# A change to a kernel

A Trainium2 kernel in raw Bass. Each change is traced through the code before it is run; then its result is given, and at the end why.

## The inputs

From the reference program:

~~~python
D_MODEL = 2048
BATCH = 1
SEQ = 512
DEPTH = 1
PLE_DIM = 256
D_CONV = D_MODEL // 2
CONV_K = 3
D_REC = D_MODEL // 2
HG_HEAD_DIM = 128
HG_HEADS = D_REC // HG_HEAD_DIM
HG_VDIM = D_REC // HG_HEADS
CHUNK = 64
EPS = 1e-6
LB_FLOOR = 1e-30
IN_SPLITS = [D_CONV, D_CONV, D_CONV, D_CONV,
             D_REC, D_REC, D_REC, D_REC,
             D_MODEL, D_MODEL]
IN_COLS = sum(IN_SPLITS)
ATTN_WIDTH = D_MODEL // 2
HEAD_DIM_ATTN = 128
N_HEADS_ATTN = ATTN_WIDTH // HEAD_DIM_ATTN
DILATION_PATTERNS = ((128, 1), (512, 4), (2048, 16))
RET_WIDTH = D_MODEL // 2
N_HEADS_RET = 4
RET_V_DIM = RET_WIDTH // N_HEADS_RET
RET_QK_DIM = RET_V_DIM // 2
RET_CHUNK = 128
MIX_WIDTH = ATTN_WIDTH + RET_WIDTH
IN_SPLIT_SIZES = (ATTN_WIDTH, ATTN_WIDTH, ATTN_WIDTH, ATTN_WIDTH,
                  N_HEADS_RET * RET_QK_DIM, N_HEADS_RET * RET_QK_DIM, RET_WIDTH, RET_WIDTH)
IN_PROJ_WIDTH = sum(IN_SPLIT_SIZES)
NORM_EPS = 1e-6
MASK_VALUE = -1e30
_drawn_inputs = setup_inputs
def setup_inputs(seed=0):
    out = dict(first_inputs(seed))
    for name, value in second_inputs(seed + 1).items():
        if name != "x":
            out[name + "_2"] = value
    return out
def setup_inputs(seed=0):
    import zlib
    import numpy as np
    out = dict(_drawn_inputs(seed))
    spreads = {}
    factors = {'norm_mix_g': 3.964,
     'hg_norm_g': 8.0,
     'ple_norm_g': 8.0,
     'final_norm_g': 2.703,
     'norm_gain_2': 8.0,
     'b_ada_2': 3.572,
     'final_gain_2': 2.844}
    for name, (base, spread) in spreads.items():
        noise = np.random.default_rng([zlib.crc32(name.encode()), seed]).standard_normal(out[name].shape)
        drawn = base * np.exp(spread * noise) if base else spread * noise
        out[name] = __import__('jax').numpy.asarray(drawn.astype(out[name].dtype))
    for name, factor in factors.items():
        out[name] = (out[name] * factor).astype(out[name].dtype)
    return out
~~~

## The kernel

This version passes the check below. Parts that the changes do not touch are left out, as marked.

~~~python
from collections import deque
import numpy as np
import concourse.bass as bass
from concourse import mybir
F32 = mybir.dt.float32
F32R = mybir.dt.float32r
F16 = mybir.dt.float16
U16 = mybir.dt.uint16
ALU = mybir.AluOpType
ACT = mybir.ActivationFunctionType
S = 512
D = 2048
EPS = 1e-6
# ... lines 14 to 29 left out
class Signal:
    def __init__(self, nc, name, by=1):
        self.sem, self.by, self.n, self.at = nc.alloc_semaphore(name), by, 0, {}
    def step(self, *events):
        self.n += self.by
        for e in events:
            assert e not in self.at, e
            self.at[e] = self.n
        return self.by
# ... lines 39 to 41 left out
    def wait_ge(self, signal, value):
        if self.met.get(signal, 0) < value:
            self.e.wait_ge(signal.sem, value)
            self.met[signal] = value
# ... lines 46 to 79 left out
def idle(n):
    for _ in range(n):
        yield
class Turns:
    def __init__(self):
        self.chores, self.specials, self.pace, self.owed = deque(), deque(), 1.0, 0.0
# ... lines 86 to 149 left out
EARLY, LATE = slice(0, 384), slice(384, 512)
# ... lines 151 to 164 left out
def build(nc, xT, pT, vec, logits, cst, masks, ident, w_in, w_a, w_b, w_o, w_gate, w_proj,
# ... lines 166 to 168 left out
    T, A, V, G, Y = (Engine(e) for e in (nc.tensor, nc.scalar, nc.vector, nc.gpsimd, nc.sync))
    base = 16512
    def sb(name, shape, dt, at):
        return nc.alloc_sbuf_tensor_at(name, [128] + shape, dt, offset=base + at)
# ... lines 173 to 179 left out
    ONES = ONES_R[:, :].bitcast(F32)
# ... lines 181 to 183 left out
    VV = sb("V", [NVEC], F32, C0 + 3072)
# ... lines 185 to 187 left out
    W0 = C0 + 3680 + 4 * NVEC
# ... lines 189 to 202 left out
    def vcol(name, j):
        a, w = VEC[name]
        assert j < w
        return VV[:, a + j:a + j + 1]
# ... lines 207 to 209 left out
    bank = [nc.alloc_psum_tensor(f"bank{i}", [128, 512], F32) for i in range(8)]
    dense = Signal(nc, "dense_matmuls")
    side = Signal(nc, "side_matmuls")
# ... lines 213 to 225 left out
    stored = Signal(nc, "out_stored", 16)
# ... lines 227 to 232 left out
    turned = [Signal(nc, f"probabilities_turned{u}", 16) for u in range(2)]
    age = list(range(8))
    held = {b: None for b in range(8)}
    banks = {}
# ... lines 237 to 243 left out
    def special_bank(key, by, event):
        b = take(1, NDENSE, 8)[0]
        banks[key] = b
        was, held[b] = held[b], (by, event)
        return bank[b], was
# ... lines 249 to 251 left out
    def pe_dense(name, xh, xl, ready, swap=False, kmap=None, fed=False, cols=slice(0, 512)):
        nk = NK[name]
        mine = take(4, 0, NDENSE)
        banks[name] = mine
# ... lines 256 to 258 left out
        for k in range(nk):
# ... lines 260 to 267 left out
            for q, i, parts in work:
# ... lines 269 to 277 left out
                for j in parts:
# ... lines 279 to 289 left out
                    ins = nc.tensor.matmul(bank[b][:, cols], l, r[:, cols], start=first, stop=final)
                    done = [(name, i)] * (j == 2 and q == nk - 1)
                    done += [("unit", n)] * (j == 2 and k % 2 == 1 and (q, i) == work[-1][:2])
                    if done:
                        ins.then_inc(dense.sem, dense.step(*done))
# ... lines 295 to 363 left out
    def load_unit():
# ... lines 365 to 367 left out
        if m >= NRAW:
            Y.wait_ge(lo, (yield lo, m - NRAW))
            if 0 <= m - NRAW - FIRST["qr", 0] < 8:
                Y.wait_ge(dve, (yield dve, ("bq", 2 * (m - NRAW - FIRST["qr", 0]) + 1)))
# ... lines 372 to 382 left out
    def ones_sum(out, src, event=None, start=True, stop=True):
        ins = nc.tensor.matmul(out[:, :], ONES, src, start=start, stop=stop)
        if event:
            ins.then_inc(side.sem, side.step(event))
# ... lines 387 to 390 left out
    def rsqrt_act(key, m, y):
        A.use(LNEXP)
        A.wait_ge(dve, (yield dve, (key, "m")))
        nc.scalar.activation(y, m, ACT.Ln).then_inc(act.sem, act.step((key, "ln")))
        A.wait_ge(act, (yield act, (key, "ln")))
        nc.scalar.activation(y, y, ACT.Exp, scale=-0.5).then_inc(act.sem, act.step((key, "y")))
# ... lines 397 to 399 left out
    def mean_dve(key, scale, m, eps=EPS):
        V.wait_ge(side, (yield side, (key, "sum")))
# ... lines 402 to 426 left out
    VN = sb("VN", [4, 512], F32, W0 + 24576)
# ... lines 428 to 435 left out
    AT = sb("AT", [512], F32, W0 + 86272)
    KT = sb("KT", [3, 128], F32, W0 + 88320)
    ST = sb("ST", [3, 128], F32, W0 + 89856)
# ... lines 439 to 441 left out
    ATD = AT[:, :].rearrange("p (c x) -> p c x", x=128)
    CH = [slice(128 * c, 128 * c + 128) for c in range(4)]
# ... lines 444 to 516 left out
    def norm0_pe():
        b, was = special_bank("r0", dve, ("r0", "m"))
# ... lines 519 to 523 left out
    def bound_act():
# ... lines 525 to 528 left out
        nc.scalar.activation(L1P, OML, ACT.Ln).then_inc(act.sem, act.step("lb_l1p"))
        A.wait_ge(dve, (yield dve, "lb_scaled"))
        nc.scalar.activation(A8, T8, ACT.Ln).then_inc(act.sem, act.step("lb_ln"))
# ... lines 532 to 553 left out
    def forget_act(half):
# ... lines 555 to 583 left out
        for i in range(4):
            A.wait_ge(act, (yield act, ("f_exp", half, i)))
            nc.scalar.activation(FT[i], FT[i], ACT.Ln, bias=1.0).then_inc(act.sem, act.step(("f_ln", half, i)))
# ... lines 587 to 609 left out
    def forget_dve(half):
# ... lines 611 to 617 left out
        for i in range(4):
            V.wait_ge(dense, (yield dense, (("fl", half), i)))
# ... lines 620 to 653 left out
    QUERIES = XX[:, 1]
    BEFORE_END, AFTER_START = slice(0, 384), slice(128, 512)
    def late(t, lev):
        h = 1 << (lev - 1)
        return t.rearrange("p (n x) -> p n x", x=2 * h)[:, :, h:]
    def hgrn_pe(i, hh):
        half = hh // 4
        kk, q = KK[:, i], Q[:, i]
        def product_bank(levels):
            b, was = special_bank(("prod", hh, levels[0]), dve, ("take", hh, levels[-1]))
            for lev in levels:
                banks["prod", hh, lev] = banks["prod", hh, levels[0]]
            if was:
                T.wait_ge(was[0], (yield was))
# ... lines 668 to 678 left out
        def within_tiles(lev, b, at):
            h = 1 << (lev - 1)
            T.wait_ge(dve, (yield dve, ("xl", hh, lev)))
            for n in range(16):
# ... lines 683 to 685 left out
                ins = nc.tensor.matmul(b[y:y + 32, c].rearrange("p (n x) -> p n x", x=h), t,
# ... lines 687 to 695 left out
        def across_halves(b):
            T.wait_ge(dve, (yield dve, ("xl", hh, 7)))
            x = level_rows(7)
            for n in range(8):
                c, p = n // 2, n % 2
                ins = tile_product(b, 64 * (c % 2) + 32 * p, 64 + 64 * (c // 2),
                                   x[:, 64 * n - 32 * p:64 * n - 32 * p + 32], x[:, 128 * c + 64:128 * c + 128])
            return ins
        def chunk_sums(b):
# ... lines 705 to 708 left out
            for c in range(3):
                ins = nc.tensor.matmul(b[:, CH[c]], KT[:, c], VN[:, c, 128 * i:128 * i + 128], start=True, stop=True)
            ins.then_inc(side.sem, side.step(("sums", hh)))
# ... lines 712 to 716 left out
        ins = yield from within_tiles(3, b, 256)
        ins.then_inc(side.sem, side.step(("prod", hh, 3)))
# ... lines 719 to 725 left out
        ins = yield from across_halves(b)
        ins.then_inc(side.sem, side.step(("prod", hh, 7)))
        yield
        yield from idle(3)
        b, was = special_bank(("sums", hh), dve, ("state", hh, 2))
        T.wait_ge(was[0], (yield was))
# ... lines 732 to 734 left out
        b, was = special_bank(("av", hh), dve, ("scaled", hh))
        T.wait_ge(was[0], (yield was))
# ... lines 737 to 739 left out
        for c in range(4):
            ins = nc.tensor.matmul(b[:, CH[c]], AT[:, CH[c]], VN[:, c, 128 * i:128 * i + 128],
                                   start=True, stop=c == 0)
            if c:
                ins = nc.tensor.matmul(b[:, CH[c]], QUERIES[:, CH[c]], ST[:, c - 1], start=False, stop=True)
            if c == 3:
                ins.then_inc(side.sem, side.step(("av", hh)))
# ... lines 747 to 799 left out
    def hgrn_dve(i, hh):
        half = hh // 4
        lf, kk, q, r = LF[:, i], KK[:, i], Q[:, i], RR[:, :]
        def take_diagonal():
# ... lines 804 to 810 left out
            for y in range(0, 128, 32):
# ... lines 812 to 814 left out
                ins = nc.vector.copy_predicated(ATD[rows, :, rows], msk, src)
            ins.then_inc(dve.sem, dve.step(("take", hh, 0)))
        def take_pairs():
# ... lines 818 to 820 left out
            for y in range(0, 128, 32):
# ... lines 822 to 824 left out
                ins = nc.vector.copy_predicated(ATD[rows, :, y + 1:y + 32:2], msk, src)
            ins.then_inc(dve.sem, dve.step(("take", hh, 1)))
# ... lines 827 to 835 left out
        def take_across(lev):
# ... lines 837 to 840 left out
            for odd in range(2):
                for p in range(2):
# ... lines 843 to 848 left out
                    ins = nc.vector.tensor_copy(dst, src)
            ins.then_inc(dve.sem, dve.step(("take", hh, lev)))
        for lev in range(1, 8):
# ... lines 852 to 869 left out
            else:
                X = level_rows(lev)
# ... lines 872 to 930 left out
        nc.vector.tensor_reduce(NO[:, 0], EE[:, 0].rearrange("p (c d) -> p c d", c=4), mybir.AxisListType.X, ALU.add
                                ).then_inc(dve.sem, dve.step((("hn", hh), "sum")))
        V.wait_ge(dve, (yield dve, (("hn", hh), "sum")))
# ... lines 934 to 962 left out
    def hgrn_sp(hh):
        yield from idle(7)
        yield from turn_keys(Y, nc.sync, hh, keys_turned, BLOCKS[:8])
        yield
        yield from idle(8)
        yield from turn_head(Y, nc.sync, hh, o_turned, BLOCKS[:8])
# ... lines 969 to 977 left out
    def conv_dve(half):
        for i in range(4):
            j = 4 * half + i
            V.wait_ge(ev_d, (yield ev_d, (("xa", half), i)))
            nc.vector.tensor_scalar(YA[:, j], CGB[:, i, 0:512], vcol("conv", j), None, ALU.mult
                                    ).then_inc(dve.sem, dve.step(("conv0", j)))
            V.wait_ge(dve, (yield dve, ("conv0", j)))
            nc.vector.scalar_tensor_tensor(out=YA[:, j], in0=CGB[:, i, 1:513], scalar=vcol("conv", 8 + j),
# ... lines 986 to 989 left out
            nc.vector.scalar_tensor_tensor(out=YA[:, j], in0=CGB[:, i, 2:514], scalar=vcol("conv", 16 + j),
# ... lines 991 to 994 left out
    def silu_act(name, tmp):
        for i in range(4):
            A.wait_ge(dense, (yield dense, (name, i)))
# ... lines 998 to 1004 left out
    def silu_dve(name, dst, ready=()):
        for i in range(4):
# ... lines 1007 to 1010 left out
            if name[0] == "og":
# ... lines 1012 to 1014 left out
                nc.vector.scalar_tensor_tensor(out=dst[i], in0=dst[i], scalar=vcol("hg_g", j), in1=TMP[:, i % 2],
# ... lines 1016 to 1043 left out
    def ada_sp():
        Y.wait_ge(xlo, (yield xlo, ("ya", 7)))
        Y.wait_ge(dve, (yield dve, ("silu", ("og", 1), 3)))
# ... lines 1047 to 1050 left out
        for n in range(192):
            q, t = divmod(n, 48)
            if n + 3 < 192:
                Y.wait_ge(dve, (yield dve, ("ada", n)))
# ... lines 1055 to 1106 left out
    BQ = sb("BQ", [512], F32, W0 + 98688)
# ... lines 1108 to 1113 left out
    def load_xt(i):
        Y.wait_ge(xlo, (yield xlo, ("m", 4 * i + 3)))
        nc.sync.dma_start(XT[:, 4 * i:4 * i + 4], xv[:, 4 * i:4 * i + 4]
                          ).then_inc(ld[f"xt{i}"].sem, ld[f"xt{i}"].step(0))
    def feed_g_act():
        for k in range(16):
            A.wait_ge(dve, (yield dve, ("gn", k)))
            A.wait_ge(dense, (yield dense, (("wo", 3), 3)))
            nc.scalar.activation(XH[:, k], GT[:, k % 4], ACT.Copy, scale=vcol("ple_g", k)
                                 ).then_inc(xhi.sem, xhi.step(("g", k)))
            yield
    def feed_g_dve():
        for k in range(17):
            if k < 16:
                V.wait_ge(dve, (yield dve, ("r_ple", "r")))
                if k < 4:
                    V.wait_ge(side, (yield side, ("r_ple", "sum")))
# ... lines 1131 to 1135 left out
            if k > 0:
                V.wait_ge(xhi, (yield xhi, ("g", k - 1)))
                nc.vector.scalar_tensor_tensor(
                    out=XL[:, k - 1], in0=GT[:, (k - 1) % 4], scalar=vcol("ple_g", k - 1),
# ... lines 1140 to 1142 left out
    def feed_xg_act():
        A.wait_ge(dve, (yield dve, "gf"))
        for k in range(16):
            A.wait_ge(dve, (yield dve, ("x2", k)))
            A.wait_ge(dense, (yield dense, ("unit", FIRST["gate", 3] + k // 2)))
            nc.scalar.activation(XH[:, k], X1[:, k], ACT.Copy, scale=GF[:, k:k + 1]
# ... lines 1149 to 1158 left out
    def feed_h2_act():
        A.wait_ge(dve, (yield dve, "mod"))
        for k in range(16):
            A.wait_ge(dve, (yield dve, ("h2n", k)))
            A.wait_ge(dense, (yield dense, ("unit", FIRST["qr", 0] + k // 2)))
            nc.scalar.activation(XH[:, k], GT[:, k % 4], ACT.Identity, bias=MOD[:, k:k + 1]
# ... lines 1165 to 1194 left out
    def spill_dve():
        V.wait_ge(dve, (yield dve, ("r_1", "r")))
        V.wait_ge(pool, (yield pool, ("acc2", 11)))
        for k in range(16):
            V.wait_ge(dve, (yield dve, ("h2n", min(k + 1, 15))))
            nc.vector.scalar_tensor_tensor(out=X1[:, k], in0=X1[:, k], scalar=vcol("fin_g", k), in1=R1,
                                           op0=ALU.mult, op1=ALU.mult).then_inc(dve.sem, dve.step(("x3", k)))
            yield
    def spill_sp():
        for k in range(16):
            if k % 4 == 3:
                Y.wait_ge(dve, (yield dve, ("x3", k)))
                nc.sync.dma_start(x3_dram[:, k - 3:k + 1], X1[:, k - 3:k + 1]
                                  ).then_inc(spilled.sem, spilled.step(k))
            if k == 15:
                Y.wait_ge(dve, (yield dve, "mod"))
# ... lines 1211 to 1214 left out
    YY = sb("Y", [16, 512], F32, W0 + 32768)
# ... lines 1216 to 1224 left out
    KR = [sb("KR0", [4, 512], F32R, W0 + 16384), sb("KR1", [4, 512], F32R, W0)]
    VAR = [sb("VR0", [4, 512], F32R, W0 + 24576), sb("VR1", [4, 512], F32R, W0 + 8192)]
    TR = sb("TR", [4, 512], F32R, W0 + 81408)
# ... lines 1228 to 1287 left out
    def retention_pe(r, left):
        for c in range(4):
            if c == 0:
                yield
            b, was = special_bank(("rs", r, c), dve, ("rp", r, c))
            T.wait_ge(was[0], (yield was))
# ... lines 1294 to 1299 left out
        for u in range(2):
            b, was = special_bank(("rv", r, u), act, ("ry", r, u))
            T.wait_ge(was[0], (yield was))
            T.wait_ge(act, (yield act, ("rvh", r, u)))
            T.wait_ge(dve, (yield dve, ("rvl", r, u)))
            for c in range(4):
                T.wait_ge(act, (yield act, ("rph", r, c)))
                T.wait_ge(dve, (yield dve, ("rpl", r, c)))
                ins = three(b[:, :], TR[:, 2 + u, 128 * c:128 * c + 128],
                            VR[:, c, 256 * r + 128 * u:256 * r + 128 * u + 128],
                            prob_high("r", r)[:, c], PL2[:, c], start=c == 0, stop=c == 3)
                if c == 3:
                    ins.then_inc(side.sem, side.step(("rv", r, u)))
            yield
        yield
        b, was = special_bank(("rn", r), dve, (("rn", r), "m"))
        T.wait_ge(was[0], (yield was))
        T.wait_ge(act, (yield act, ("rsqh", r)))
        T.wait_ge(dve, (yield dve, ("rsql", r)))
        ones_sum2(b, TQ[:, 1], TQ[:, 0], (("rn", r), "sum"))
# ... lines 1320 to 1322 left out
    def retention_act(r, left):
# ... lines 1324 to 1331 left out
        nc.scalar.activation(TB[:, :], CT[:, 0], ACT.Exp, scale=LG[:, r:r + 1]
                             ).then_inc(act.sem, act.step(("rex", r)))
        nc.scalar.activation(TP, CT[:, 1], ACT.Exp, scale=LG[:, 4 + r:5 + r]
# ... lines 1335 to 1347 left out
        for u in range(2):
# ... lines 1349 to 1353 left out
            nc.scalar.activation(TN[:, u], YY[:, 8 + 2 * r + u], ACT.Square
# ... lines 1355 to 1415 left out
    def attention_pe(h, left):
        half, j = h // 4, h % 4
        def scores(i):
            b, was = special_bank(("as", h, i), dve, ("amax", h, i))
            T.wait_ge(was[0], (yield was))
# ... lines 1421 to 1432 left out
        yield from idle(4)
    def values_pe(h):
        half, j = h // 4, h % 4
        b, was = special_bank(("av", 8 + h), act, ("ay", h))
        T.wait_ge(was[0], (yield was))
# ... lines 1438 to 1441 left out
        for c in range(4):
            ins = three(b[:, :], KR[half][:, j, 128 * c:128 * c + 128],
                        VAR[half][:, c, 128 * j:128 * j + 128], prob_high("h", h)[:, c], PL2[:, c],
                        start=c == 0, stop=c == 3)
            if c == 3:
                ins.then_inc(side.sem, side.step(("ao", h)))
    def last_values_pe(left):
        yield from idle(3)
# ... lines 1450 to 1452 left out
    def attention_act(h, left):
        def soft(i):
# ... lines 1455 to 1457 left out
            nc.scalar.activation(PP[:, i % 2], PP[:, i % 2], ACT.Exp, bias=st[:, 1:2]
# ... lines 1459 to 1462 left out
        for i in range(4):
# ... lines 1464 to 1475 left out
            nc.scalar.activation(PP[:, i % 2], PP[:, i % 2], ACT.Copy, scale=st[:, 3:4]
# ... lines 1477 to 1485 left out
        yield from idle(2)
    def turned_act(h, u):
        A.wait_ge(turned[u], (yield turned[u], (h, u)))
# ... lines 1489 to 1499 left out
    def last_values_act(left):
        yield from turned_act(7, 1)
        yield from idle(4)
# ... lines 1503 to 1505 left out
    def attention_dve(h, left):
# ... lines 1507 to 1528 left out
        def turn(i):
            u = i // 2
            V.wait_ge(act, (yield act, ("an", h, i)))
            if h:
                V.wait_ge(turned[u], (yield turned[u], (h - 1, u)))
# ... lines 1534 to 1588 left out
    def attention_sp(h):
        for u in range(2):
            yield from idle(3 if u else 5)
            Y.wait_ge(dve, (yield dve, ("atr", h, 2 * u)))
            Y.wait_ge(dve, (yield dve, ("atr", h, 2 * u + 1)))
            Y.wait_ge(side, (yield side, ("ao", h - 1) if h else ("rv", 3, 1)))
            for sj in range(4):
                for ti in range(4):
                    nc.sync.dma_start(PTQ[32 * sj:32 * sj + 32, ti:16:4, 64 * u:64 * u + 64],
                                      ZT[h // 4][u][32 * ti:32 * ti + 32, sj:16:4].rearrange("p c t x -> p c (t x)")
                                      ).then_inc(turned[u].sem, turned[u].step(*([(h, u)] if sj == ti == 3 else [])))
            yield
        yield from idle(2)
    TZ = sb("TZ", [4, 512], F32, W0 + 81408)
    X3 = sb("X3", [16, 512], F32, W0)
    A2 = sb("A2", [512], F32, W0 + 73728)
# ... lines 1605 to 1612 stand in the diff
    def y_made(k):
        return (dve, ("y", k)) if k >= 8 else (act, ("ay", k))
    def z_rest_dve(zb):
        for i in range(4):
            V.wait_ge(act, (yield act, ("zsig", zb + i)))
            V.wait_ge(ev_d, (yield ev_d, (("z", zb), i)))
# ... lines 1619 to 1621 left out
    def feed_y_act():
        for k in KORDER:
            A.wait_ge(dve, (yield dve, ("gated", k)))
            A.wait_ge(dense, (yield dense, ("unit", FIRST["z", 4] + k // 2)))
# ... lines 1626 to 1634 left out
    def pe():
        shared[0] = True
        turns = pe_turns
# ... lines 1638 to 1657 left out
        turns.specials.append(idle(8))
# ... lines 1659 to 1663 left out
        for g in range(4):
            yield from pe_dense(("gb", g), XH, XL, "h")
            if g == 3:
# ... lines 1667 to 1669 left out
                turns.specials.append(idle(16))
# ... lines 1671 to 1673 left out
        for g in range(4):
            yield from pe_dense(("proj", g), PH, PL, "p")
            if g == 0:
                b, was = special_bank("r_ple", dve, ("r_ple", "m"))
                T.wait_ge(was[0], (yield was))
                T.wait_ge(pool, (yield pool, ("acc1", 15)))
                ones_sum(b, AC[:, 0], ("r_ple", "sum"))
                turns.specials.append(idle(16))
# ... lines 1682 to 1707 left out
            if zb == 4:
                yield from turns.finish(turns.specials)
        shared[0] = True
        for b in (7, 6):
            age.remove(b)
            age.insert(2, b)
# ... lines 1714 to 1720 stand in the diff
    def second_norm_pe():
        yield from idle(5)
        keys = ("r_12", "r_1", "bias")
        taken = [special_bank(key, dve, "bias" if key == "bias" else (key, "m")) for key in keys]
        for n, key in enumerate(keys):
            age.remove(banks[key])
            age.insert(n, banks[key])
        for n, key in enumerate(keys[:2]):
            b, was = taken[n]
            T.wait_ge(was[0], (yield was))
            T.wait_ge(dve, (yield dve, ("acc2", 15, 0)))
            T.wait_ge(dve, (yield dve, "acc12"))
            ones_sum(b, AC[:, 1 - n], (key, "sum"))
        yield
        yield from idle(8)
        b, was = taken[2]
        T.wait_ge(was[0], (yield was))
        T.wait_ge(dve, (yield dve, ("bq", 15)))
        for i in range(4):
            t = slice(128 * i, 128 * i + 128)
            ins = nc.tensor.matmul(b[:, t], BQ[:, t], ONES, start=True, stop=True)
        ins.then_inc(side.sem, side.step("bias"))
        yield
    def late_dense_pe():
        b, was = special_bank("late", dve, ("o1", 3))
        T.wait_ge(was[0], (yield was))
        for q in range(16):
            kk, m = KORDER[q], FIRST["out", 3] + q // 2
            wh, wl = high_of(m)[:, q % 2], low_of(m)[:, q % 2]
# ... lines 1750 to 1757 stand in the diff
        T.wait_ge(was[0], (yield was))
        T.wait_ge(dve, (yield dve, "acc3_15"))
        nc.tensor.matmul(b[:, EARLY], ONES, A2[:, EARLY], start=True, stop=True
                         ).then_inc(side.sem, side.step(("r_out", "sum")))
        T.wait_ge(ld["x3_3"], (yield ld["x3_3"], 0))
        T.wait_ge(ld["idn"], (yield ld["idn"], 0))
        for i in range(4):
            nc.tensor.matmul(bank[banks["late"]][:, CH[i]], X3[:, 12 + i, LATE], IDN[:, :], start=False, stop=False)
        b, was = special_bank("c_out", dve, "e0")
        T.wait_ge(was[0], (yield was))
        T.wait_ge(pool, (yield pool, ("acc3", 11)))
        nc.tensor.matmul(b[:, 0:1], A2[:, LATE], ONES[:, 0:1], start=True, stop=True
                         ).then_inc(side.sem, side.step("c_out"))
    def late_norm_pe():
# ... lines 1772 to 1778 stand in the diff
            ins.then_inc(side.sem, side.step(("turned", g)))
    def act_program():
        turns = act_turns
        A.use(LNEXP)
        nc.scalar.dma_start(VV[:, :], vec).then_inc(ld["vec"].sem, ld["vec"].step(0))
# ... lines 1784 to 1786 left out
        for half in range(2):
# ... lines 1788 to 1795 left out
            for i in range(4):
                A.wait_ge(dense, (yield dense, (("q", half), i)))
# ... lines 1798 to 1805 left out
            for i in range(4):
                A.wait_ge(dense, (yield dense, (("iv", half), i)))
# ... lines 1808 to 1812 left out
            for i in range(4):
                A.wait_ge(dense, (yield dense, (("cg", half), i)))
# ... lines 1815 to 1827 left out
        for g in range(4):
# ... lines 1829 to 1832 left out
            for i in range(4):
                A.wait_ge(dense, (yield dense, (("ga", g), i)))
# ... lines 1835 to 1839 left out
        o_feed = Feed(split_act("o", YH, O, O_MADE, (dense, (("wa", 3), 3))))
        for g in range(4):
# ... lines 1842 to 1844 left out
            for i in range(4):
                A.wait_ge(dense, (yield dense, (("gb", g), i)))
# ... lines 1847 to 1853 left out
            if g == 3:
                yield from turns.finish(turns.specials)
                turns.pace = 1.0
                m_feed = Feed(split_act("m", XH, M, M_MADE, (dense, (("gb", 3), 3))))
# ... lines 1858 to 1860 left out
        for g in range(4):
            yield from act_dense(("wo", g), None if g else m_feed)
            if g == 0:
                A.wait_ge(ld["p"], (yield ld["p"], 0))
                A.wait_ge(xlo, (yield xlo, ("o", 7)))
                A.wait_ge(dense, (yield dense, (("wb", 3), 3)))
                for k in range(2):
                    nc.scalar.copy(PH[:, k], PR[:, k]).then_inc(xhi.sem, xhi.step(("p", k)))
            for i in range(4):
# ... lines 1870 to 1880 left out
                nc.scalar.activation(dst, X1[:, j], ACT.Square).then_inc(act.sem, act.step(("sq1", j)))
        for g in range(4):
            yield from act_dense(("proj", g))
            for i in range(4):
                j = 4 * g + i
                A.wait_ge(dense, (yield dense, (("proj", g), i)))
# ... lines 1887 to 1892 left out
        for g in range(4):
            if g == 3:
                turns.specials.append(idle(2))
                turns.specials.append(rows_of(xg_feed["act"], 12))
            yield from act_dense(("gate", g), g_feed["act"])
            for i in range(4):
                A.wait_ge(dense, (yield dense, (("gate", g), i)))
# ... lines 1900 to 1911 left out
            for i in range(4):
                A.wait_ge(dve, (yield dve, ("x2", 12 + i)))
                for u in range(2):
                    if i > 1:
                        A.wait_ge(dve, (yield dve, ("acc2", 10 + i, u)))
                    nc.scalar.activation(SQ2[:, 2 + 2 * u + i % 2], X1[:, 12 + i], ACT.Square,
                                         scale=vcol("fin_g", 12 + i) if u else 1.0
# ... lines 1919 to 1922 left out
        A.wait_ge(dve, (yield dve, "bias"))
        for i in range(4):
            A.wait_ge(ev_d, (yield ev_d, (("qr", 0), i)))
            nc.scalar.activation(YY[:, 8 + 2 * i], YY[:, 8 + 2 * i], ACT.Identity, bias=BV[:, i:i + 1]
                                 ).then_inc(act.sem, act.step(("q_r", i)))
        yield from act_dense(("kr", 0), h2_feed["act"])
        for i in range(4):
            A.wait_ge(dense, (yield dense, (("kr", 0), i)))
            nc.scalar.activation(YY[:, 9 + 2 * i], bank[banks["kr", 0][i]][:, :], ACT.Copy, scale=SCALE
# ... lines 1932 to 1936 left out
        nc.scalar.activation(L8, L8, ACT.Exp, scale=-1.0).then_inc(act.sem, act.step("lg1"))
        A.wait_ge(act, (yield act, "lg1"))
        nc.scalar.activation(L8, L8, ACT.Ln, bias=1.0).then_inc(act.sem, act.step("lg2"))
        for half in range(2):
            yield from act_dense(("vr", half))
            A.wait_ge(spilled, (yield spilled, 15))
            for i in range(4):
                A.wait_ge(dense, (yield dense, (("vr", half), i)))
# ... lines 1945 to 1950 left out
        for half in range(2):
            K, Vt = (KB, VB) if half else (KA0, VA0)
            yield from act_dense(("qa", half))
            for i in range(4):
                A.wait_ge(dense, (yield dense, (("qa", half), i)))
                nc.scalar.activation(YY[:, 4 * half + i], bank[banks["qa", half][i]][:, :], ACT.Copy, scale=SCALE
# ... lines 1957 to 1959 left out
            for name, dst in (("ka", K), ("va", Vt)):
                yield from act_dense((name, half))
                A.wait_ge(side, (yield side, ("rv", 3 if half else 1, 1)))
                for i in range(4):
                    if half and name == "va" and i == 2:
                        A.wait_ge(turned[1], (yield turned[1], (3, 1)))
                    A.wait_ge(dense, (yield dense, ((name, half), i)))
# ... lines 1967 to 1971 left out
        for zb in ZBASE:
            if zb == 4:
                turns.chores.append(idle(5))
# ... lines 1975 to 1983 left out
            for i in range(4):
                A.wait_ge(dense, (yield dense, (("z", zb), i)))
# ... lines 1986 to 1990 left out
            if zb != 4:
                turns.chores.append(idle(4))
        for g in range(3):
# ... lines 1994 to 1997 left out
            for i in range(4):
# ... lines 1999 to 2002 left out
                nc.scalar.activation(G2[:, i] if j else A2[:, :], X3[:, j], ACT.Square
                                     ).then_inc(act.sem, act.step(("sq3", j)))
                A.wait_ge(act, (yield act, ("sq3", j)))
                nc.scalar.activation(X3[:, j], X3[:, j], ACT.Copy, scale=vcol("fg2", j)
# ... lines 2007 to 2009 left out
        for i in range(4):
            A.wait_ge(ev_d, (yield ev_d, (("out", 3), i)))
            A.wait_ge(pool, (yield pool, ("acc3", 8 + i)))
            nc.scalar.activation(G2[:, i, EARLY], X3[:, 12 + i, EARLY], ACT.Square
# ... lines 2014 to 2016 left out
    def squares_act(g):
        for j in range(4 * g, 4 * g + 4):
            A.wait_ge(dve, (yield dve, ("x2", j)))
            for u in range(2):
                scale = vcol("fin_g", j) if u else 1.0
                if j == 0:
                    A.wait_ge(side, (yield side, ("r_ple", "sum")))
                    dst = AC[:, u]
                else:
                    A.wait_ge(dense, (yield dense, (("proj", 3), 3)))
                    if j > 1:
                        A.wait_ge(pool, (yield pool, ("acc2u", u, j - 1)))
                    dst = SQ2[:, u]
                nc.scalar.activation(dst, X1[:, j], ACT.Square, scale=scale
                                     ).then_inc(act.sem, act.step(("sq2u", u, j)))
# ... lines 2032 to 2054 stand in the diff
    def root_steps(key, m, y, t):
        V.wait_ge(act, (yield act, (key, "y")))
        nc.vector.tensor_tensor(t, y, y, ALU.mult).then_inc(dve.sem, dve.step((key, "t0")))
        V.wait_ge(dve, (yield dve, (key, "t0")))
        nc.vector.scalar_tensor_tensor(out=t, in0=t, scalar=-0.5, in1=m, op0=ALU.mult, op1=ALU.mult
                                       ).then_inc(dve.sem, dve.step((key, "t")))
# ... lines 2061 to 2064 left out
    def last_norms_dve():
        V.wait_ge(pool, (yield pool, ("acc3h", 1)))
        for j in (14, 15):
            V.wait_ge(act, (yield act, ("sq3", j)))
            if j == 15:
                V.wait_ge(dve, (yield dve, "acc3_14"))
# ... lines 2071 to 2116 stand in the diff
        yield from idle(2)
        for n in (14, 16):
            yield from xg_feed["act"].upto(n)
            yield
        yield from idle(2)
        yield from rsqrt_act("r_12", NN[:, 0], R12)
# ... lines 2123 to 2127 left out
    def second_norm_dve():
# ... lines 2129 to 2141 left out
        nc.vector.scalar_tensor_tensor(out=AC[:, 1], in0=AC[:, 0], scalar=EPS, in1=AC[:, 1], op0=ALU.mult, op1=ALU.add
# ... lines 2143 to 2146 left out
        yield from idle(2)
        yield from mean_dve("r_12", 1.0 / D, NN[:, 0], eps=EPS * EPS)
        yield from mean_dve("r_1", 1.0 / D, AC[:, 0])
# ... lines 2150 to 2156 left out
        V.wait_ge(side, (yield side, "bias"))
        nc.vector.tensor_copy(BV, bank[banks["bias"]][:, :].rearrange("p (i t) -> p i t", i=4)[:, :, 0]
                              ).then_inc(dve.sem, dve.step("bias"))
        yield
    def dve_program():
        turns = dve_turns
# ... lines 2163 to 2165 left out
        turns.specials.append(start_part("dve", bound_dve(),
                                         rsqrt_dve("r0", 1.0 / D, SC[:, 3], R0[:, :], SC[:, 4])))
        yield from dve_dense(("fl", 0), raw_feed["dve"], 1)
        yield from turns.finish(turns.specials)
        for half in range(2):
# ... lines 2171 to 2187 left out
            for i in range(4):
                V.wait_ge(dense, (yield dense, (("xa", half), i)))
# ... lines 2190 to 2197 left out
            for i in range(4):
                j = 4 * half + i
                V.wait_ge(dense, (yield dense, (("bg", half), i)))
# ... lines 2201 to 2212 left out
        for g in range(4):
# ... lines 2214 to 2218 left out
            for i in range(4):
                V.wait_ge(dense, (yield dense, (("wa", g), i)))
# ... lines 2221 to 2224 left out
        for g in range(4):
# ... lines 2226 to 2234 left out
            for i in range(4):
                j = 4 * g + i
                V.wait_ge(dense, (yield dense, (("wb", g), i)))
# ... lines 2238 to 2244 left out
        for g in range(4):
# ... lines 2246 to 2251 left out
            for i in range(4):
                j = 4 * g + i
                V.wait_ge(dense, (yield dense, (("wo", g), i)))
# ... lines 2255 to 2257 left out
        for g in range(4):
            yield from dve_dense(("proj", g))
            if g == 0:
                yield from rsqrt_dve("r_ple", 1.0 / D, NN[:, 0], NN[:, 1], NN[:, 2])
# ... lines 2262 to 2268 left out
        for g in range(4):
            if g == 3:
                turns.specials.append(idle(2))
# ... lines 2272 to 2288 left out
        for i in range(4):
            V.wait_ge(dense, (yield dense, (("qr", 0), i)))
            nc.vector.tensor_tensor(YY[:, 8 + 2 * i], bank[banks["qr", 0][i]][:, :], R12, ALU.mult
                                    ).then_inc(ev_d.sem, ev_d.step((("qr", 0), i)))
        turns.specials.append(idle(4))
# ... lines 2294 to 2314 left out
        for zb in ZBASE:
            if zb == 4:
                turns.chores.append(idle(5))
# ... lines 2318 to 2333 left out
        for g in range(4):
            yield from dve_dense(("out", g), y_feed["dve"])
            for i in range(4):
                j = 4 * g + i
                V.wait_ge(dense, (yield dense, (("out", g), i)))
                V.wait_ge(ld[f"x3_{g}"], (yield ld[f"x3_{g}"], 0))
                if g < 3:
                    ins = nc.vector.scalar_tensor_tensor(
                        out=X3[:, j], in0=bank[banks["out", g][i]][:, :], scalar=MOD[:, 32 + j:33 + j],
                        in1=X3[:, j], op0=ALU.mult, op1=ALU.add)
                else:
                    ins = nc.vector.tensor_tensor(X3[:, j, EARLY], X3[:, j, EARLY], bank[banks["out", g][i]][:, EARLY],
                                                  ALU.add)
                ins.then_inc(ev_d.sem, ev_d.step((("out", g), i)))
        yield from turns.finish(turns.specials)
        yield from to_end(last_norms_dve())
    def pool_program():
        G.wait_ge(dense, (yield dense, (("fl", 0), 3)))
# ... lines 2352 to 2377 left out
        G.wait_ge(spilled, (yield spilled, 15))
        G.wait_ge(xlo, (yield xlo, ("h2", 15)))
        nc.gpsimd.dma_start(CT[:, :, :], cst[:, 0:2 * TOEP].rearrange("p (a b) -> p a b", a=2)
                            ).then_inc(ld["cst"].sem, ld["cst"].step("first"))
        nc.gpsimd.dma_start(CM[:, :, :], cst[:, 2 * TOEP:].rearrange("p (a b) -> p a b", a=3)
# ... lines 2383 to 2389 stand in the diff
        for i in range(2):
            G.wait_ge(act, (yield act, ("sq3", 12 + i)))
            G.wait_ge(pool, (yield pool, ("acc3h", i - 1) if i else ("acc3", 11)))
            nc.gpsimd.tensor_tensor(A2[:, EARLY], A2[:, EARLY], G2[:, i, EARLY], ALU.add
                                    ).then_inc(pool.sem, pool.step(("acc3h", i)))
    def sp():
        turns = sp_turns
# ... lines 2397 to 2424 left out
        turns.specials.append(idle(8))
# ... lines 2426 to 2437 left out
        Y.wait_ge(dense, (yield dense, (("wb", 3), 3)))
        yield from load_xt(0)
        yield from load_xt(1)
        def load_rest():
            yield from idle(5)
            yield from load_xt(2)
            yield from idle(4)
# ... lines 2445 to 2448 left out
        Y.wait_ge(xlo, (yield xlo, ("o", 7)))
# ... lines 2450 to 2457 left out
        turns.specials.append(idle(6))
# ... lines 2459 to 2470 left out
        Y.wait_ge(side, (yield side, ("ao", 7)))
        Y.wait_ge(spilled, (yield spilled, 15))
        for i in range(4):
            nc.sync.dma_start(X3[:, 4 * i:4 * i + 4], x3_dram[:, 4 * i:4 * i + 4]
                              ).then_inc(ld[f"x3_{i}"].sem, ld[f"x3_{i}"].step(0))
        Y.wait_ge(gate_row, (yield gate_row, 0))
# ... lines 2477 to 2484 left out
        Y.wait_ge(stored, stored.n)
        Y.wait_ge(spilled, spilled.n)
    write_out({"pe": pe(), "act": act_program(), "dve": dve_program(), "pool": pool_program(), "sp": sp()})
    assert made == {"hi": len(UNITS), "lo": len(UNITS), "load": len(UNITS)}, made
def constants():
    d = np.arange(TOEP)[None, :] - 384 - np.arange(128)[:, None]
    n = abs(d)
    count = (n <= 64).astype(int) + ((n <= 256) & (n % 4 == 0)) + ((n <= 1024) & (n % 16 == 0))
    cst = np.concatenate([np.maximum(d, 0), np.maximum(-d, 0), d >= 0, d <= 0, count], 1).astype(np.float16)
    s, t = np.arange(128)[:, None], np.arange(128)[None, :]
# ... lines 2495 to 2498 left out
    return cst, np.concatenate(masks, 1).astype(np.uint16), np.eye(128, dtype=np.float32)
def kernel(**inputs):
    import concourse.bacc as bacc
    from concourse.bass_utils import run_bass_kernel_spmd
    i = {k: np.asarray(v) for k, v in inputs.items()}
    def cols(v):
        return np.ascontiguousarray(v.reshape(-1, 128).T)
    vec = np.concatenate([cols(i[n]) for n in (
        "norm_mix_g", "conv_w", "lb_param", "hg_norm_g", "ple_norm_g", "final_norm_g",
        "norm_gain_2", "b_ada_2", "final_gain_2")], 1)
    logits = np.concatenate([i["ret_decay_logit_f_2"].reshape(1, 4), i["ret_decay_logit_b_2"].reshape(1, 4)], 1)
    cst, masks, ident = constants()
    arrays = {
        "xT": np.ascontiguousarray(i["x"][0].T), "pT": np.ascontiguousarray(i["p"][0, 0].T),
        "vec": vec, "logits": logits, "cst": cst, "masks": masks, "ident": ident,
        "w_in": i["w_in"][0], "w_a": i["w_a_out"][0], "w_b": i["w_b_out"][0], "w_o": i["w_o"][0],
        "w_gate": i["w_ple_gate"][0], "w_proj": i["w_ple_proj"][0], "w_ada": i["w_ada_2"][0].reshape(4, 512, 48, 128).transpose(0, 2, 3, 1).reshape(192, 128, 512),
        "crow": i["c_2"].reshape(1, D), "fg2row": i["final_gain_2"][1536:].reshape(1, 512),
        "w_in2": i["w_in_2"][0], "w_out2": i["w_out_2"][0],
    }
    arrays = {f"in_{k}": np.ascontiguousarray(v) for k, v in arrays.items()}
    nc = bacc.Bacc("TRN2", target_bir_lowering=False, num_devices=1)
    args = {k[3:]: nc.dram_tensor(k, v.shape, mybir.dt.from_np(v.dtype), kind="ExternalInput").ap()
            for k, v in arrays.items()}
    out = nc.dram_tensor("out", (S * D,), F32, kind="ExternalOutput").ap()
# ... lines 2524 to 2527 stand in the diff
~~~

## The check

Each version is built for the chip and then run in the instruction-level simulator with its race detector on. The run must end, and the outputs must be finite and agree with the reference within bounds. A version can fail by a data race, a semaphore race, a deadlock, NaN or inf, wrong values, a read of memory that it has not written, or a refusal by the build. The simulator fills memory that was never written with NaN and refuses most reads of bytes that still belong to an earlier tile.

## Change 1, to the kernel above

~~~diff
--- before.py
+++ after.py
@@ -1605,8 +1605,9 @@
     G2 = sb("G2", [4, 512], F32, W0 + 75776)
     N2 = sb("N2", [3, 512], F32, W0 + 83968)
     OT = sb("OT", [2048], F32, 0)
-    S3, MC, YC, TC, E0 = (N2[:, i, 384 + j:385 + j] for i, j in ((0, 0), (0, 1), (1, 0), (2, 0), (2, 1)))
-    ov = out[0:384 * D].rearrange("(k p s) -> p k s", p=128, s=384)
+    XO = sb("XO", [16, 384], F32, W0 + 32768)
+    S3, MC, YC, TC, E0, EPS1 = (N2[:, i, 384 + j:385 + j] for i, j in ((0, 0), (0, 1), (1, 0), (2, 0), (2, 1), (0, 2)))
+    ov = out[0:384 * D].rearrange("(p k s) -> p k s", k=16, s=384)
     ot = out[384 * D:].rearrange("(t r) -> t r", t=128)
     ZNEXT = {8: 12, 12: 0, 0: 4}
     ZBASE = (8, 12, 0, 4)
@@ -1714,7 +1715,7 @@
         for g in range(3):
             yield from pe_dense(("out", g), XH, XL, "y", kmap=KORDER, fed=True)
         yield from pe_dense(("out", 3), XH, XL, "y", kmap=KORDER, fed=True, cols=EARLY)
-        turns.specials.append(idle(3))
+        turns.specials.append(idle(2))
         turns.specials.append(early_norm_pe())
         yield from late_dense_pe()
         yield from late_norm_pe()
@@ -1750,8 +1751,8 @@
             nc.tensor.matmul(b[:, :], XH[:, kk, LATE], wh, start=q == 0, stop=False)
             nc.tensor.matmul(b[:, :], XL[:, kk, LATE], wh, start=False, stop=False)
             ins = nc.tensor.matmul(b[:, :], XH[:, kk, LATE], wl, start=False, stop=q == 15)
-            if q == 15:
-                ins.then_inc(dense.sem, dense.step("late"))
+            if q % 2:
+                ins.then_inc(dense.sem, dense.step(*[("kept", q // 2)] + ["late"] * (q == 15)))
             yield from pe_turns.after_step()
     def early_norm_pe():
         b, was = special_bank("r_out", dve, ("r_out", "m"))
@@ -1772,7 +1773,7 @@
         for g in range(3):
             for k in range(4 * g, 4 * g + 4):
                 T.wait_ge(act, (yield act, ("x4", k)))
-            b, was = special_bank(("turned", g), dve if g == 2 else act, ("o1", g))
+            b, was = special_bank(("turned", g), act, ("o1", g))
             T.wait_ge(was[0], (yield was))
             for n in range(4):
                 ins = nc.tensor.transpose(b[:, CH[n]], X3[:, 4 * g + n, LATE], IDN[:, :])
@@ -2032,23 +2033,26 @@
             yield
             yield
     def early_norm_act():
-        A.wait_ge(dve, (yield dve, ("r_out", "m")))
-        nc.scalar.activation(N2[:, 1, EARLY], N2[:, 0, EARLY], ACT.Ln).then_inc(act.sem, act.step(("r_out", "ln")))
+        A.wait_ge(pool, (yield pool, "eps"))
+        A.wait_ge(side, (yield side, ("r_out", "sum")))
+        nc.scalar.activation(N2[:, 1, EARLY], bank[banks["r_out"]][:, EARLY], ACT.Ln, bias=EPS1, scale=1.0 / D
+                             ).then_inc(act.sem, act.step(("r_out", "ln")))
         A.wait_ge(act, (yield act, ("r_out", "ln")))
         nc.scalar.activation(N2[:, 1, EARLY], N2[:, 1, EARLY], ACT.Exp, scale=-0.5
                              ).then_inc(act.sem, act.step(("r_out", "y")))
     def late_norm_act():
         A.wait_ge(dense, (yield dense, "late"))
         A.wait_ge(pool, (yield pool, ("acc3h", 0)))
-        nc.scalar.activation(G2[:, 0], bank[banks["late"]][:, :], ACT.Square).then_inc(act.sem, act.step("sq_late"))
+        nc.scalar.activation(G2[:, 0], bank[banks["late"]][:, :], ACT.Square, accum_out=S3
+                             ).then_inc(act.sem, act.step("s3"))
         A.wait_ge(dve, (yield dve, "e0"))
-        A.wait_ge(dve, (yield dve, "s3"))
+        A.wait_ge(act, (yield act, "s3"))
         nc.scalar.activation(YC, S3, ACT.Ln, bias=E0, scale=1.0 / D).then_inc(act.sem, act.step(("c_out", "ln")))
         A.wait_ge(act, (yield act, ("c_out", "ln")))
         nc.scalar.activation(YC, YC, ACT.Exp, scale=-0.5).then_inc(act.sem, act.step(("c_out", "y")))
         A.wait_ge(lo, (yield lo, LASTU[-1]))
         A.wait_ge(dve, (yield dve, ("c_out", "r")))
-        for g in range(2):
+        for g in range(3):
             A.wait_ge(side, (yield side, ("turned", g)))
             nc.scalar.activation(OT[:, 512 * g:512 * g + 512], bank[banks["turned", g]][:, :], ACT.Copy, scale=YC
                                  ).then_inc(act.sem, act.step(("o1", g)))
@@ -2071,46 +2075,41 @@
             nc.vector.tensor_tensor(A2[:, EARLY], A2[:, EARLY], G2[:, j - 12, EARLY], ALU.add
                                     ).then_inc(dve.sem, dve.step(f"acc3_{j}"))
         m, y, t = (N2[:, i, EARLY] for i in range(3))
-        V.wait_ge(side, (yield side, ("r_out", "sum")))
+        V.wait_ge(act, (yield act, ("r_out", "ln")))
         nc.vector.tensor_scalar(m, bank[banks["r_out"]][:, EARLY], 1.0 / D, EPS, ALU.mult, ALU.add
                                 ).then_inc(dve.sem, dve.step(("r_out", "m")))
         yield from root_steps("r_out", m, y, t)
-        for k in range(0, 12, 2):
-            for i in range(2):
+        for k, n in ((0, 1), (1, 1), (2, 2), (4, 2), (6, 2), (8, 2), (10, 2)):
+            for i in range(n):
                 V.wait_ge(act, (yield act, ("x4", k + i)))
-            nc.vector.tensor_tensor(X3[:, k:k + 2, EARLY], X3[:, k:k + 2, EARLY],
-                                    y.unsqueeze(1).broadcast_to([128, 2, 384]), ALU.mult
+            V.wait_ge(dense, (yield dense, ("kept", (384 * (k + n) - 1) // 1024)))
+            nc.vector.tensor_tensor(XO[:, k:k + n], X3[:, k:k + n, EARLY],
+                                    y.unsqueeze(1).broadcast_to([128, n, 384]), ALU.mult
                                     ).then_inc(dve.sem, dve.step(("out", k)))
-            if k == 0:
+            if k == 1:
                 V.wait_ge(side, (yield side, "c_out"))
                 nc.vector.tensor_scalar(E0, bank[banks["c_out"]][:, 0:1], 1.0 / D, EPS, ALU.mult, ALU.add
                                         ).then_inc(dve.sem, dve.step("e0"))
         for k in range(12, 16):
             nc.vector.scalar_tensor_tensor(
-                out=X3[:, k, EARLY], in0=X3[:, k, EARLY], scalar=vcol("fg2", k), in1=y, op0=ALU.mult,
+                out=XO[:, k], in0=X3[:, k, EARLY], scalar=vcol("fg2", k), in1=y, op0=ALU.mult,
                 op1=ALU.mult).then_inc(dve.sem, dve.step(("out", k)))
             if k == 13:
-                V.wait_ge(act, (yield act, "sq_late"))
-                nc.vector.tensor_reduce(S3, G2[:, 0], axis=mybir.AxisListType.X, op=ALU.add
-                                        ).then_inc(dve.sem, dve.step("s3"))
-                V.wait_ge(dve, (yield dve, "s3"))
+                V.wait_ge(act, (yield act, "s3"))
                 nc.vector.scalar_tensor_tensor(out=MC, in0=S3, scalar=1.0 / D, in1=E0, op0=ALU.mult, op1=ALU.add
                                                ).then_inc(dve.sem, dve.step(("c_out", "m")))
             if k == 14:
                 V.wait_ge(dve, (yield dve, ("c_out", "m")))
                 yield from root_steps("c_out", MC, YC, TC)
-        V.wait_ge(side, (yield side, ("turned", 2)))
-        nc.vector.tensor_scalar(OT[:, 1024:1536], bank[banks["turned", 2]][:, :], YC, None, ALU.mult
-                                ).then_inc(dve.sem, dve.step(("o1", 2)))
         V.wait_ge(ld["gain"], (yield ld["gain"], 0))
         nc.vector.scalar_tensor_tensor(out=OT[:, 1536:2048], in0=bank[banks["late"]][:, :], scalar=YC, in1=GN[:, :],
                                        op0=ALU.mult, op1=ALU.mult).then_inc(dve.sem, dve.step(("o1", 3)))
     def last_stores_sp():
-        for k, n in ((0, 2), (2, 2), (4, 2), (6, 2), (8, 2), (10, 2), (12, 2), (14, 1), (15, 1)):
+        for k, n in ((0, 1), (1, 1), (2, 2), (4, 2), (6, 2), (8, 2), (10, 2), (12, 2), (14, 1), (15, 1)):
             Y.wait_ge(dve, (yield dve, ("out", 13 if k == 12 else k)))
-            nc.sync.dma_start(ov[:, k:k + n], X3[:, k:k + n, EARLY]).then_inc(stored.sem, stored.step(("early", k)))
-        for g in (0, 2, 1, 3):
-            Y.wait_ge(dve if g > 1 else act, (yield dve if g > 1 else act, ("o1", g)))
+            nc.sync.dma_start(ov[:, k:k + n], XO[:, k:k + n]).then_inc(stored.sem, stored.step(("early", k)))
+        for g in (0, 1, 3, 2):
+            Y.wait_ge(dve if g == 3 else act, (yield dve if g == 3 else act, ("o1", g)))
             nc.sync.dma_start(ot[:, 512 * g:512 * g + 512], OT[:, 512 * g:512 * g + 512]
                               ).then_inc(stored.sem, stored.step(("late", g)))
     def second_norm_act():
@@ -2383,7 +2382,9 @@
                             ).then_inc(ld["cst"].sem, ld["cst"].step(0))
         for j in range(1, 12):
             G.wait_ge(act, (yield act, ("sq3", j)))
-            if j > 1:
+            if j == 1:
+                nc.gpsimd.memset(EPS1, EPS).then_inc(pool.sem, pool.step("eps"))
+            else:
                 G.wait_ge(pool, (yield pool, ("acc3", j - 1)))
             nc.gpsimd.tensor_tensor(A2[:, :], A2[:, :], G2[:, j % 4], ALU.add
                                     ).then_inc(pool.sem, pool.step(("acc3", j)))
@@ -2524,4 +2525,4 @@
     build(nc, out=out, **args)
     r = run_bass_kernel_spmd(nc, [arrays], core_ids=[0])
     early, late = np.split(r.results[0]["out"], [384 * D])
-    return np.concatenate([early.reshape(D, 384).T, late.reshape(128, D)], 0)[None]
+    return np.concatenate([early.reshape(128, 16, 384).transpose(2, 1, 0).reshape(384, D), late.reshape(128, D)], 0)[None]
~~~

### Trace

1. Hunks in order.
- XO [16,384] F32 at W0+32768; EPS1 = N2[:, 0, 386]; `ov` becomes (p k s).
- idle(3) becomes idle(2) ahead of `early_norm_pe`.
- `late_dense_pe` increments `dense` at every odd q, naming ("kept", q//2); "late" stays at q=15.
- The bank of ("turned", 2) is released by `act`.
- `early_norm_act` takes Ln straight from bank r_out with bias EPS1. `late_norm_act` gets its sum by `accum_out=S3`, event "s3" moves to `act`, and g runs over 3.
- `last_norms_dve`: m waits for the ACT Ln; products go to XO in groups (0,1),(1,1),(2,2)..(10,2) with "kept" waits; E0 after k=1; the reduce and its DVE "s3" wait are gone; o1,2 is gone.
- Stores read XO. Pool memsets EPS1 at j=1. The host reshapes.

2. Output layout. `ov` has strides 6144, 384, 1 for p, k, s. The host does reshape(128,16,384), transpose(2,1,0), then reshape(384, D), which gives column k*128+p at row s. That matches `cols` and the tile order. Element count is 384*2048 in both. The layout is consistent.

3. Events of `dense`. `*[("kept", q // 2)] + ["late"] * (q == 15)` unpacks the summed list: q=1 gives kept 0, q=9 gives kept 4, q=15 gives kept 7 and late. No name repeats, and each odd q has one `then_inc` by one.

4. XO bytes. XO spans 24576 bytes, W0+32768 to W0+57344, inside the YY range. YY's rows feed XH/XL before out 0 can finish, so those reads precede. The word "kept" suggests the out-3 weights live here. The waits by group: k=0 gives 383//1024 = 0; k=1 gives 767//1024 = 0; k=4 gives 2303//1024 = 2; k=10 gives 4607//1024 = 4. Rows 12 and 13 have no new wait. Row 13 covers floats 4992 to 5375, past float 5120. Is that unit 5's weight, still unread? `high_of` and `low_of` are left out. A budget helps: YY's 32768 bytes plus the 8192 up to A2 at W0+73728 make 40960, exactly five units of high and low at 4096 each, the last three staying in the rings. With five highs first, float 5120 starts the low of unit 0, which kept 4 covers. The printed lines do not prove this layout, so a residual risk stays. Rows 14 and 15 come after `act` "s3", which follows "late".

5. Stores. SP waits ("out", 0), ("out", 1), 2, 4, 6, 8, 10, then 13 for the pair 12-13, then 14 and 15. Every name is stepped, and DVE is FIFO. XO is not rewritten, and the last wait is `stored.n`.

6. EPS1. Byte W0+83968+1544 = W0+85512 falls in TZ[2, 2]. Are TZ's readers done when Pool writes it? Pool first waits for ("sq3", 1), which needs output of the out-0 group, whose matmuls need all sixteen fed Y rows and therefore every gated product. The z reads are over. The memset writes SBUF only, which Pool may do, and ACT waits for "eps" before using it. Columns 0 to 383 of row 0 do not touch column 386.

7. Ln from PSUM. ACT waits side ("r_out", "sum"). DVE reads the same bank only after `act` ("r_out", "ln"), so the two reads do not meet in one bank. The release event ("r_out", "m") follows both. `root_steps` waits for y before it touches it. Value: ln(sum/D + 1e-6), as before. There is no cycle, since ACT's Ln needs only PE and Pool.

8. Square with accumulator. ACT waits "late" and ("acc3h", 0), then writes G2[:, 0] and S3. S3 = N2[0, 384] has no other live user. The Trainium skill's page on ScalarE activation tables says the accumulator output adds the fp32 results along the free dimension, which is the sum wanted. ACT waits for its own "s3" before the Ln reads S3. DVE reads bank "late" for o1,3 only after that, so no collision.

9. The removed block on DVE. Before, `V.wait_ge(dve, (yield dve, "s3"))` stood in front of MC. As a count on `dve`, it also covered "e0", stepped earlier by the same engine. Now only `V.wait_ge(act, (yield act, "s3"))` stands there, and MC is computed with `in0=S3, ... in1=E0`. E0 was written by DVE after k=1. What orders that write with this read?
- DVE's last own wait before E0 is within `root_steps` for r_out, whose values are lower than e0's.
- From k=2 to 13 DVE waits only ("x4", ..) on `act` and ("kept", ..) on `dense`.
- `act` "s3" is incremented by the Square, which is issued before `A.wait_ge(dve, (yield dve, "e0"))`, so it carries nothing about e0.
- PE's late matmuls do not wait for e0; only a later taker of the c_out bank would.
So no semaphore path leads from the write of E0 to DVE's read of it.

10. Does queue order suffice? The Trainium skill's VectorE page says the DRAIN does not make a same-engine read-after-write safe, but measured that one intervening DVE op removes the stale read. Here seven instructions lie between (k=2,4,6,8,10,12,13), so the values would be right. A race detector going by semaphores is stricter. The kernel's habit fits that: `A.wait_ge(act, ("sq3", j))` stands even before a same-engine overwrite of X3, and `V.wait_ge(dve, ("c_out", "m"))` stands although the k=14 product intervenes. Outside PE, no other printed same-engine dependence was found without a wait.

11. Remaining places. MC to `root_steps` keeps its "m" wait. The third OT copy on ACT uses YC after ("c_out", "r"), and the bank of turned 2 is read by ACT only, matching its release. SP picks `dve` only for g=3. PE's idle change shifts issue positions only.

12. Weighing. Layout, values, banks and the order of stores hold. The unordered pair, DVE's write of E0 and DVE's read of E0 for MC, exists on every schedule because the wait that covered it went with the reduce. Second is row 13 of XO, dependent on unseen placement. Both would be reported as data races. The forecast is a data race on E0, with the doubt being whether the detector accepts in-order DVE work at that distance.

Verdict before the run: it fails with a data race (chance of passing: 35 in 100).

### Result

The version failed with a data race.

~~~text
RaceCondition: Single-core race (core 0)
READ(N2_142) without proper synchronization with prior op WRITE(N2_142) which is DVE instruction #2233, but this READ is only synchronized with DVE instructions through #2230.
Prior Instruction I-22677 : DVE TensorScalarPtr wait:S[side_matmuls]>=107 out=[dt.float32@N2_142_set+1409:[[1536, 128], [1, 1]]] in=[dt.float32@bank6_set:[[512, 128], [1, 1]], 0.00048828125, 0.000001] op0=AluOpType.mult reverse0=False op1=AluOpType.add reverse1=False apply_transpose=False is_tensor_scalar_addr=False is_scalar_tensor_tensor=False is_tensor_tensor_scan=False negate_second_output=False  update:S[dve_work]++1
Current Instruction I-22690 : DVE TensorScalarPtr wait:S[act_work]>=545 out=[dt.float32@N2_142_set+385:[[1536, 128], [1, 1]]] in=[dt.float32@N2_142_set+384:[[1536, 128], [1, 1]], 0.00048828125, dt.float32@N2_142_set+1409:[[1536, 128], [1, 1]]] op0=AluOpType.mult reverse0=False op1=AluOpType.add reverse1=False apply_transpose=False is_tensor_scalar_addr=False is_scalar_tensor_tensor=True is_tensor_tensor_scan=False negate_second_output=False  update:S[dve_work]++1
~~~

## Trying a fix

Step 9 found it: N2_142 offset 1409 is E0 (2*512+385), written as DVE #2233 and read for MC at 385. The MC instruction waits only for act_work 545; DVE's own count reaches 2230. The repair must supply DVE's wait for "e0".

~~~diff
--- before.py
+++ after.py
@@ -2097,4 +2097,5 @@
             if k == 13:
                 V.wait_ge(act, (yield act, "s3"))
+                V.wait_ge(dve, (yield dve, "e0"))
                 nc.vector.scalar_tensor_tensor(out=MC, in0=S3, scalar=1.0 / D, in1=E0, op0=ALU.mult, op1=ALU.add
                                                ).then_inc(dve.sem, dve.step(("c_out", "m")))
~~~

The wait raises DVE's own count to 2233 before MC reads E0, while the `act` wait still covers S3. "e0" is stepped earlier on DVE and depends on nothing after MC, so no cycle arises. The row 13 product precedes MC in DVE order and drew no message. Rows 14 and 15, the last OT copies and the host reshape come later and may hide a second fault; their printed waits look sufficient. Chance of passing: 88 in 100.

The patched version passed the check.

The pass confirms that the one missing wait was the fault, and that the later rows and copies hid no second one from the check; the patched version was not run on a chip. The patch cures it and gives up no part of the change. In the try, "DVE's own count reaches 2230" and "raises DVE's own count to 2233" misread the message: those are DVE instruction numbers, and it prints no count of `dve_work`.

## Why change 1 failed

The rule that decides the case comes from the message: a DVE read after a DVE write, with no drain between, needs a semaphore path. Before the change, the wait for DVE's later "s3" supplied it, since a later count of the same semaphore also covers "e0". The Trainium skill's VectorE page measured one intervening DVE op removing the stale read; with seven here, a chip would likely compute the right value.

The trace in hindsight. Step 9 decided it. Step 10 counted seven intervening products, which is right, and correctly set the checker above queue order.

After step 5's "the last wait is `stored.n`" the code still calls `Y.wait_ge(spilled, spilled.n)`, which adds no wait, since SP has already waited for `spilled` 15. Step 7 leaves out DVE where it says that "ACT's Ln needs only PE and Pool": PE's sum itself waits for DVE's "acc3_15". That addition stands ahead of m in DVE's order, so there is still no cycle.

Step 4 rested on a guessed placement of the last weights, since `high_of` and `low_of` are left out. Its arithmetic on row 13 holds: floats 4992 to 5375. Step 12 is false in saying that "Both would be reported as data races". The patched version keeps the same XO rows and "kept" waits and passes, so the second suspicion was no fault for the check. The doubt in step 12, whether the detector accepts in-order DVE work at that distance, is settled: it does not.

To carry over. When a change moves an event to another engine's semaphore and drops a wait on the old one, list every earlier event that the old count also covered, and find a remaining path of waits for each operand still read or overwritten, same-engine ones included.
